# A change to a kernel

A Trainium2 kernel in Tile. Each change is traced through the code before it is run; then its result is given, and at the end why.

## The inputs

From the reference program:

~~~python
D_MODEL = 1024
BATCH = 1
SEQ = 512
DEPTH = 1
D_MIX = D_MODEL
N_HEADS = 8
N_KV_HEADS = 2
HEAD_DIM = 64
D_ATTN = N_HEADS * HEAD_DIM
D_KV = N_KV_HEADS * HEAD_DIM
WINDOW = 128
BLOCK = 128
D_GMLP = D_MIX - D_ATTN
CHUNK = 128
N_GMLP_GROUPS = 8
GMLP_GROUP_DIM = D_GMLP // N_GMLP_GROUPS
D_IN = D_ATTN + 2 * D_KV + 2 * D_GMLP
N_EXPERTS = 16
CAPACITY_FACTOR = 2
D_FF_EXPERT = 2816
EPS = 1e-6
MASK_VALUE = -1e30
kernel_name = "hymba_ec_hybrid_encoder_block"
_drawn_inputs = setup_inputs
def setup_inputs(seed: int = 0) -> dict:
    key = jax.random.key(seed)
    ks = jax.random.split(key, 24)
    nrm = jax.random.normal
    L, D = DEPTH, D_MODEL
    return {
        "x": nrm(ks[0], (BATCH, SEQ, D), jnp.float32),
        "c": nrm(ks[1], (BATCH, D), jnp.float32),
        "w_ada": nrm(ks[2], (L, D, 6 * D), jnp.float32) * (0.5 * D ** -0.5),
        "b_ada": 0.01 * nrm(ks[3], (L, 6 * D), jnp.float32),
        "norm_pre_mix": 1.0 + 0.1 * nrm(ks[4], (L, D), jnp.float32),
        "norm_post_mix": 1.0 + 0.1 * nrm(ks[5], (L, D), jnp.float32),
        "w_in": nrm(ks[6], (L, D, D_IN), jnp.float32) * D ** -0.5,
        "sink": 0.5 * nrm(ks[7], (L, N_HEADS), jnp.float32),
        "sgu_ln_g": 1.0 + 0.1 * nrm(ks[8], (L, D_GMLP), jnp.float32),
        "sgu_ln_b": 0.01 * nrm(ks[9], (L, D_GMLP), jnp.float32),
        "w_s": nrm(ks[10], (L, N_GMLP_GROUPS, CHUNK, CHUNK), jnp.float32) * CHUNK ** -0.5,
        "b_s": 1.0 + 0.1 * nrm(ks[11], (L, N_GMLP_GROUPS, CHUNK), jnp.float32),
        "norm_out_attn": 1.0 + 0.1 * nrm(ks[12], (L, D_ATTN), jnp.float32),
        "norm_out_gmlp": 1.0 + 0.1 * nrm(ks[13], (L, D_GMLP), jnp.float32),
        "w_out": nrm(ks[14], (L, D_MIX, D), jnp.float32) * D_MIX ** -0.5,
        "norm_pre_ffn": 1.0 + 0.1 * nrm(ks[15], (L, D), jnp.float32),
        "norm_post_ffn": 1.0 + 0.1 * nrm(ks[16], (L, D), jnp.float32),
        "w_router": nrm(ks[17], (L, D, N_EXPERTS), jnp.float32) * D ** -0.5,
        "w_gate": nrm(ks[18], (L, N_EXPERTS, D, D_FF_EXPERT), jnp.float32) * D ** -0.5,
        "w_up": nrm(ks[19], (L, N_EXPERTS, D, D_FF_EXPERT), jnp.float32) * D ** -0.5,
        "w_down": nrm(ks[20], (L, N_EXPERTS, D_FF_EXPERT, D), jnp.float32) * D_FF_EXPERT ** -0.5,
    }
def setup_inputs(seed=0):
    import zlib
    import numpy as np
    out = dict(_drawn_inputs(seed))
    spreads = {}
    factors = {'sink': 6.305, 'sgu_ln_b': 17.039}
    for name, (base, spread) in spreads.items():
        noise = np.random.default_rng([zlib.crc32(name.encode()), seed]).standard_normal(out[name].shape)
        drawn = base * np.exp(spread * noise) if base else spread * noise
        out[name] = __import__('jax').numpy.asarray(drawn.astype(out[name].dtype))
    for name, factor in factors.items():
        out[name] = (out[name] * factor).astype(out[name].dtype)
    return out
~~~

## The kernel

This version passes the check below. Parts that the changes do not touch are left out, as marked.

~~~python
from contextlib import ExitStack
import concourse.bass as bass
import concourse.tile as tile
from concourse import mybir
from concourse._compat import with_exitstack
F32 = mybir.dt.float32
F32R = mybir.dt.float32r
BF16 = mybir.dt.bfloat16
I32 = mybir.dt.int32
AF = mybir.ActivationFunctionType
OP = mybir.AluOpType
P = 128
S, D = 512, 1024
NB = S // P
KD = D // P
NH, NKV, HD = 8, 2, 64
DA = NH * HD
DKV = NKV * HD
DG = D - DA
NG = 8
DIN = DA + 2 * DKV + 2 * DG
NE = 16
FF = 2816
# ... lines 24 to 34 stand in the diff
                  sgu_ln_b, w_s, b_s, norm_out_attn, norm_out_gmlp, w_out, norm_pre_ffn,
                  norm_post_ffn, w_router, w_gate, w_up, w_down, out):
    nc = tc.nc
    cp = ctx.enter_context(tc.tile_pool(name="cp", bufs=1))
# ... lines 39 to 46 stand in the diff
        return cp.tile([P] + shape, dt, name=name, tag=f"place{i}")
    def bank(name="b"):
# ... lines 49 to 70 stand in the diff
        for h in range(2):
            t = slot([FF], name="qtr")
            if q == 0:
                a = t[:, :2048].rearrange("p (k s w) -> p k s w", k=8, s=2)
                for k in range(KD):
                    nc.sync.dma_start(a[:, k], ada[:, k, 0:2, h * P:(h + 1) * P])
            else:
                a = t[:, :2048].rearrange("p (k s w) -> p k s w", k=4, s=2)
                for k in range(4):
                    nc.sync.dma_start(a[:, k], ada[:, h * 4 + k, 0:2, q * 256:(q + 1) * 256])
# ... lines 81 to 89 stand in the diff
                          norm_out_attn[0, g * 256:(g + 1) * 256].rearrange("(j d) -> j d", d=HD))
    np1 += 4
    nsink = wk.tile([P, NH], F32, name="nsink")
    nc.sync.dma_start(nsink, sink.to_broadcast([P, NH]))
    wr = cp.tile([P, KD, NE], F32, name="wr")
    nc.sync.dma_start(wr, w_router[0].rearrange("(k p) e -> p k e", p=P))
    sgu = wk.tile([P, 2 * D], F32, name="sgu")
    wsT, lng, lnb = sgu[:, :D].rearrange("p (g t) -> p g t", g=NG), sgu[:, D:D + DG], sgu[:, D + DG:]
    nc.sync.dma_start(lng, sgu_ln_g.to_broadcast([P, DG]))
# ... lines 99 to 126 stand in the diff
        dist, neg = t2k([3 * P]), t2k([3 * P])
        nc.gpsimd.iota(dist, pattern=[[1, 3 * P]], base=-P, channel_multiplier=-1,
                       allow_small_or_imprecise_dtypes=True)
        nc.gpsimd.tensor_scalar(neg, dist, -1.0, 0.0, op0=OP.mult, op1=OP.add)
# ... lines 131 to 137 left out
    def rsqrt(dst, v, n):
        i = rs.tile([P, n], I32, name="rs_i", tag=f"rs_i{n}")
        nc.vector.tensor_scalar(i, v.bitcast(I32), 1, None, op0=OP.logical_shift_right)
        nc.vector.tensor_scalar(i, i, -1.0, float(0x5F3759DF), op0=OP.mult, op1=OP.add)
        h = rs.tile([P, n], F32, name="rs_h", tag=f"rs_h{n}")
        nc.vector.tensor_scalar(h, v, -0.5, None, op0=OP.mult)
        y = i.bitcast(F32)
        t = rs.tile([P, n], F32, name="rs_t", tag=f"rs_t{n}")
        for r in range(3):
            nc.vector.tensor_tensor(t, y, y, op=OP.mult)
            nc.vector.tensor_tensor(t, t, h, op=OP.mult)
            o = dst if r == 2 else rs.tile([P, n], F32, name="rs_y", tag=f"rs_y{n}")
            nc.vector.scalar_tensor_tensor(o, t, 1.5, y, op0=OP.add, op1=OP.mult)
            y = o
    def sumsq(dst, src, junk):
        nc.scalar.activation(junk, src, AF.Square, accum_out=dst)
    def rms(src, n, junk, dst=None):
        parts = src if isinstance(src, list) else [src]
        ss = rs.tile([P, len(parts)], F32, name="ss", tag=f"ss{len(parts)}")
        for i, p in enumerate(parts):
            sumsq(ss[:, i:i + 1], p, junk[:, :p.shape[1]])
        if len(parts) > 1:
            nc.vector.tensor_tensor(ss[:, 0:1], ss[:, 0:1], ss[:, 1:2], op=OP.add)
        v = rs.tile([P, 1], F32, name="vv")
        nc.vector.tensor_scalar(v, ss[:, 0:1], 1.0 / n, EPS, op0=OP.mult, op1=OP.add)
        r = rs.tile([P, 1], F32, name="rr", bufs=4) if dst is None else dst
        rsqrt(r, v, 1)
        return r
    pc = [cp.tile([P, 64], F32, name=f"pc{i}") for i in range(2)]
    def pcol(nm, k, n=1):
        i, r = col[nm]
        return pc[i][:, r + k:r + k + n]
    def param_cols(i, n):
        p = bank("pp")
        nc.tensor.transpose(p[:, :n], prm[:n, i], ident[:n, :n])
        nc.vector.tensor_copy(pc[i][:, :n], p[:, :n])
    param_cols(0, np0)
    cs = cp.tile([P, 8], F32, name="cs")
    nc.scalar.activation(cs, pcol("c", 0, 8), AF.Silu)
    for o in (8, 32):
        nc.vector.tensor_scalar(pcol("ba", o, 8), pcol("ba", o, 8), 1.0, None, op0=OP.add)
    junk = wk.tile([P, D], BF16, name="junk")
# ... lines 180 to 217 stand in the diff
        return pt[:, :n].rearrange("p (q j z) -> p q j z", j=4, z=32)[:, :, :, 0]
    def mod1_cols(q):
# ... lines 220 to 227 stand in the diff
    def mod1_first(k):
        pm = bank("pm")
        for kk in range(0, KD, 2):
            for j in range(4):
# ... lines 232 to 238 stand in the diff
        nc.vector.tensor_tensor(s1[:, k:k + 1], s1[:, k:k + 1], pcol("npm", k), op=OP.mult)
# ... lines 240 to 250 stand in the diff
    def mm3(o, ah, al, bh, bl, start, stop):
        nc.tensor.matmul(o, ah, bh, start=start, stop=False)
        nc.tensor.matmul(o, ah, bl, start=False, stop=False)
        nc.tensor.matmul(o, al, bh, start=False, stop=stop)
    qkp = [bank("qkp") for _ in range(6)]
    def qkv(k):
        w = qtr[k][1]
        wh, wl = wparts()
        vh, vl = wparts()
        split(wh[:, :512].rearrange("p (j g d) -> p g j d", g=2, j=4),
              wl[:, :512].rearrange("p (j g d) -> p g j d", g=2, j=4),
              w[:, :512].rearrange("p (g j d) -> p g j d", g=2, j=4))
        split(vh[:, :256], vl[:, :256], w[:, 512:])
# ... lines 264 to 271 stand in the diff
    modulate(1)
    for q in range(1, 4):
# ... lines 274 to 286 stand in the diff
        nc.scalar.activation(qT[:, m], qkp[m], AF.Copy, scale=-HD ** -0.5)
    v_sb = wk.tile([P, NB, DKV], F32, name="v_sb")
    vT = t2k([S])
    nc.vector.tensor_copy(vT, qkp[5])
    pv = bank("pv")
    for b in range(NB):
        nc.tensor.transpose(pv[:, b * P:(b + 1) * P], vT[:, b * P:(b + 1) * P], ident)
    nc.vector.tensor_copy(v_sb.rearrange("p b d -> p (b d)"), pv)
    vn = place(0, [NB, DG], F32, "vn")
    us = []
    probs, po = {}, {}
    def attn_scores(n, j):
# ... lines 299 to 305 stand in the diff
        for g in range(2):
            h = g * 4 + j
            sp = bank("sp")
            nc.tensor.matmul(sp[:, :w], qT[g * 64:(g + 1) * 64, j, n * P:(n + 1) * P],
                             kT[g * 64:(g + 1) * 64, k0 * P:k1 * P], start=True, stop=True)
            nc.vector.tensor_tensor_reduce(out=pr[:, g, :w], in0=sp[:, :w], in1=bias[:, h, off:off + w],
                                           scale=1.0, scalar=nsink[:, h:h + 1], op0=OP.add, op1=OP.min,
# ... lines 313 to 319 left out
    def attn_out(n, j):
        k0, k1 = max(0, n - 1), min(NB, n + 2)
        w = (k1 - k0) * P
        if j == 0:
            po[n] = bank("po")
        pT = []
        for g in range(2):
            pt = bank("ptr")
            for i in range(k1 - k0):
                nc.tensor.transpose(pt[:, i * P:(i + 1) * P], probs[n, j][:, g, i * P:(i + 1) * P], ident)
            pT.append(t2k([3 * P]))
            if g:
                nc.vector.tensor_copy(pT[g][:, :w], pt[:, :w])
            else:
                nc.scalar.activation(pT[g][:, :w], pt[:, :w], AF.Copy)
        for i in range(k1 - k0):
            for g in range(2):
                nc.tensor.matmul(po[n][g * HD:(g + 1) * HD, j * P:(j + 1) * P], v_sb[:, k0 + i, g * HD:(g + 1) * HD],
                                 pT[g][:, i * P:(i + 1) * P], start=(i == 0), stop=(i == k1 - k0 - 1))
    mix = {}
# ... lines 340 to 344 left out
    va = cp.tile([P, NB], F32, name="va")
    def attn_end(n):
        mh, ml = mix_parts(n, 0)
        nc.scalar.activation(mh, po[n], AF.Copy)
        nc.vector.tensor_tensor(ml, po[n], mh.bitcast(F32), op=OP.subtract)
        sq = t2k([S])
        nc.scalar.activation(sq, po[n], AF.Square)
        p = bank("pva")
# ... lines 353 to 361 stand in the diff
        nc.vector.bn_aggr(mv, st)
        nc.vector.tensor_scalar(mv[:, 1:2], mv[:, 1:2], EPS, None, op0=OP.add)
        r = rs.tile([P, 1], F32, name="rln")
        rsqrt(r, mv[:, 1:2], 1)
        nc.vector.tensor_scalar(v, v, mv[:, 0:1], r, op0=OP.subtract, op1=OP.mult)
        nc.gpsimd.tensor_tensor(v, v, lng, op=OP.mult)
        nc.gpsimd.tensor_tensor(v, v, lnb, op=OP.add)
    def spatial():
        for g in range(0, NG, 2):
            pz = bank("pz")
            for r in range(2):
                nc.tensor.matmul(pz[:, r * 256:(r + 1) * 256], wsT[:, g + r], vn[:, :, (g + r) * 64:(g + r + 1) * 64],
                                 start=True, stop=True)
            for r in range(2):
                u = us[0][:, :, (g + r) * 64:(g + r + 1) * 64]
                nc.vector.scalar_tensor_tensor(u, pz[:, r * 256:(r + 1) * 256].rearrange("p (b c) -> p b c", b=NB),
                                               pcol("bs", g + r), u, op0=OP.add, op1=OP.mult)
    def gmlp(b):
        z = us[0][:, b]
        vg = rs.tile([P, 1], F32, name="vg")
        sumsq(vg, z, junk[:, :DG])
        nc.vector.tensor_scalar(vg, vg, 1.0 / DG, EPS, op0=OP.mult, op1=OP.add)
        nc.vector.tensor_tensor(vg, vg, va[:, b:b + 1], op=OP.mult)
        r = rs.tile([P, 1], F32, name="rr", bufs=4)
        rsqrt(r, vg, 1)
        nc.vector.tensor_scalar(z, z, r, va[:, b:b + 1], op0=OP.mult, op1=OP.mult)
        p = bank("mx")
        for k in range(4):
            nc.tensor.transpose(p[:, k * P:(k + 1) * P], z[:, k * P:(k + 1) * P], ident)
        mh, ml = mix_parts(b, 1)
        nc.scalar.activation(mh, p, AF.Copy)
        nc.vector.tensor_tensor(ml, p, mh.bitcast(F32), op=OP.subtract)
# ... lines 394 to 439 stand in the diff
            for k in range(4):
                kk = i * 4 + k
# ... lines 442 to 498 stand in the diff
                r0 = g * 256 + kk * P
                nc.sync.dma_start(t[g * HD:(g + 1) * HD], w_out[0, r0:r0 + P, :].rearrange("(j d) f -> d j f", d=HD))
        else:
            nc.sync.dma_start(t, rows_of(w_out[0, kk * 256:(kk + 1) * 256, :]))
# ... lines 503 to 527 stand in the diff
            sumsq(ss[:, hf:hf + 1], py[hf], jk[:, cc])
            nc.vector.tensor_tensor(t[:, cc], py[hf], G0[:, cc], op=OP.mult)
        v = rs.tile([P, 1], F32, name="vy")
        nc.vector.tensor_scalar(v, va[:, b:b + 1], EPS * D, ss[:, 0:1], op0=OP.mult, op1=OP.add)
        nc.vector.tensor_scalar(v, v, ss[:, 1:2], 1.0 / D, op0=OP.add, op1=OP.mult)
        r = rs.tile([P, 1], F32, name="rr", bufs=4)
        rsqrt(r, v, 1)
        xb = x_sb[:, b]
        nc.vector.scalar_tensor_tensor(xb, t, r, xb, op0=OP.mult, op1=OP.add)
    def affinity(b):
        xb = x_sb[:, b]
        jk = wk.tile([P, D], BF16, name="jk")
        hT = wk.tile([P, KD, P], F32, name="hT")
        for i in range(2):
            p = bank("ph")
            for k in range(4):
                nc.tensor.transpose(p[:, k * P:(k + 1) * P], xb[:, (i * 4 + k) * P:(i * 4 + k + 1) * P], ident)
            pv = p.rearrange("p (k t) -> p k t", k=4)
            if i:
                nc.vector.tensor_copy(hT[:, 4:8], pv)
            else:
# ... lines 549 to 558 stand in the diff
        sm = rs.tile([P, 1], F32, name="sm")
        nc.scalar.activation(lg, lg, AF.Exp, bias=mx, accum_out=sm)
# ... lines 561 to 588 stand in the diff
        for b in range(NB):
            nc.tensor.transpose(p[:, b * P:(b + 1) * P], afs[:, b, e:e + 1].to_broadcast([P, P]), ident)
        rank = rs.tile([P, NB], F32, name="rank")
        for b in range(NB):
            o = (NB - 1 - b) * P
            nc.vector.scalar_tensor_tensor(scr, p, afs[:, b, e:e + 1], before[:, o:o + S],
                                           op0=OP.subtract, op1=OP.is_gt, accum_out=rank[:, b:b + 1])
        nc.vector.tensor_tensor(oh, iota64.unsqueeze(1).to_broadcast([P, NB, CAP]),
# ... lines 597 to 611 stand in the diff
            nc.tensor.matmul(pgc[:, 0:1], oh2[:, b].rearrange("p a c -> p (a c)"), aff[:, b, e:e + 1],
                             start=(b == 0), stop=(b == NB - 1))
        gc = rs.tile([P, 1], F32, name="gc")
        nc.vector.tensor_copy(gc, pgc[:, 0:1])
        GC[e] = gc
        po = bank("pot")
        for b in range(NB):
            nc.tensor.transpose(po[:, b * P:(b + 1) * P], oh2[:, b].rearrange("p a c -> p (a c)"), ident)
        ot = otb[e % 2]
        nc.scalar.activation(ot, po, AF.Copy)
        OT[e] = ot
    NW = [512, 512, FH - 1024]
    def up_proj(e, w):
        pb = [bank("pf") for _ in range(3)]
        for k in range(KD):
            t = chunk(w[0, e, k * P:(k + 1) * P, :])
            for n in range(3):
                for h in range(2):
                    o = h * FH + n * 512
# ... lines 631 to 640 stand in the diff
            nc.vector.tensor_tensor(hs, pu[n][:, :NW[n]], hs, op=OP.mult)
        hv = hid.rearrange("p (c j) -> p j c", j=NJ)
        for j0 in range(0, NJ, 4):
            n = min(4, NJ - j0)
            p = bank("pht")
# ... lines 646 to 651 stand in the diff
            for q in range(4):
                t = chunk(wd[:, q * FF:(q + 1) * FF])
                o = q * FF
                while o < (q + 1) * FF:
                    j, r = divmod(o, D)
                    dh, c0 = divmod(r, 512)
                    n = min(512 - c0, (q + 1) * FF - o)
                    nc.tensor.matmul(pd[dh * 64:(dh + 1) * 64, c0:c0 + n], hT[:, j, h * CAP:(h + 1) * CAP],
                                     t[:, o - q * FF:o - q * FF + n], start=(h == 0 and j == 0),
                                     stop=(h == 1 and j == NJ - 1))
                    o += n
        nc.vector.tensor_scalar(oe, pd, GC[e], None, op0=OP.mult)
        if e == 0:
            Y.extend(place(i, [2, D], F32, "y") for i in range(2))
        for b in range(NB):
            for dh in range(2):
# ... lines 668 to 692 stand in the diff
_OUTS = [((1, 512, 1024), 'float32')]
def kernel(**inputs):
    import numpy as _np
# ... lines 696 to 701 left out
    for name in _INS:
        a = _np.ascontiguousarray(inputs[name])
        arrays[f"in_{name}_dram"] = a
        args.append(nc.dram_tensor(f"in_{name}_dram", a.shape, _mybir.dt.from_np(a.dtype), kind="ExternalInput").ap())
    for i, (shape, dtype) in enumerate(_OUTS):
        dt = _mybir.dt.from_np(_np.dtype(dtype))
        args.append(nc.dram_tensor(f"out_{i}_dram", shape, dt, kind="ExternalOutput").ap())
# ... lines 709 to 713 left out
~~~

## The check

Each version is built for the chip and then run in the instruction-level simulator with its race detector on. The run must end, and the outputs must be finite and agree with the reference within bounds. A version can fail by a data race, a semaphore race, a deadlock, NaN or inf, wrong values, a read of memory that it has not written, or a refusal by the build. The simulator fills memory that was never written with NaN and refuses most reads of bytes that still belong to an earlier tile. Tile gives a tile its slot at its first write; tiles of one tag take their slots in the order in which the code first writes them, while other ready work may be reordered; a deadlock over slots is found when the kernel is built. The race detector takes semaphore waits and drains, with what follows from them, as order. Queue order serves between TensorE's matmuls and transposes, except in the row-tile case below; on another engine it does not order a compute instruction's write after an earlier compute instruction's read, whatever the distance. It also counts as data races, when nothing orders them, two engines on one PSUM bank and 32-partition quadrant, reads included; two matmuls from different row tiles of one tiling mode into one bank and quadrant; and two Pool instructions in which different Q7 cores both read or both write the same 16 partitions, the cores being counted from each operand's start partition. A wait on an engine's compute instruction covers its earlier compute instructions. Most reads of SBUF or PSUM bytes last written under another tensor's name are refused, padding included.

## Change 1, to the kernel above

~~~diff
--- before.py
+++ after.py
@@ -24,11 +24,10 @@
 FH = FF // 2
 CAP = 2 * S // NE
 EPS = 1e-6
-N1, N2 = 6, 7
+N1, N2, N3 = 6, 2, 4
 _SET = dict(dynamic_dma_scratch_size=1024)
 NJ = FH // P
-ORDER = ("A0 g0 g1 A1 g2 m0 g3 m1 B0 g4 m2 g5 m3 A2 g6 m4 g7 m5 V0 V1 V2 V3 B1 u0 m6 u1 m7 A3 u2 n0 u3 n1 "
-         "B2 u4 n2 u5 n3 u6 u7 U0 U1 U2 U3 S B3 Z0 Z1 Z2 Z3")
+LAG = 4
 TINY = 2.0 ** -126
 @with_exitstack
 def encoder_block(ctx, tc, x, c, w_ada, b_ada, norm_pre_mix, norm_post_mix, w_in, sink, sgu_ln_g,
@@ -39,8 +38,11 @@
     rs = ctx.enter_context(tc.tile_pool(name="rs", bufs=2))
     sl = ctx.enter_context(tc.tile_pool(name="sl", bufs=N1))
     ps = ctx.enter_context(tc.tile_pool(name="ps", bufs=8, space=bass.MemoryType.PSUM))
-    pre = ExitStack()
-    wk = pre.enter_context(tc.tile_pool(name="wk", bufs=1))
+    def phase(name, side, bufs=1):
+        st = ExitStack()
+        return st, st.enter_context(tc.tile_pool(name=name, bufs=bufs, side=side, reuse_waits="tile"))
+    closeL, left = phase("left", "left")
+    closeR, wk = phase("right", "right")
     def slot(shape, name="s"):
         return sl.tile([P] + shape, F32, name=name, tag="slot")
     def place(i, shape, dt, name):
@@ -49,22 +51,21 @@
         return ps.tile([P, 512], F32, name=name, tag="bank")
     def rows_of(ap):
         return ap.rearrange("(k p) f -> p k f", p=P)
+    def by_row(v):
+        return v.rearrange("(k p) -> k p", p=P)
+    prm = wk.tile([P, 2, P], F32, name="prm")
+    col = {}
+    def params(i, lst):
+        row = 0
+        for nm, ap, n in lst:
+            nc.sync.dma_start(prm[row:row + n, i], ap)
+            col[nm] = (i, row)
+            row += n
+        return row
+    np0 = params(0, (("c", by_row(c[0]), 8), ("ba", by_row(b_ada[0]), 48), ("npm", by_row(norm_pre_mix[0]), 8)))
     x_sb = cp.tile([P, NB, D], F32, name="x_sb")
     for b in range(NB):
         nc.sync.dma_start(x_sb[:, b, :], x[0, b * P:(b + 1) * P, :])
-    prm = wk.tile([P, 2, P], F32, name="prm")
-    col = {}
-    def params(i, queue, lst):
-        row = 0
-        for nm, ap, n in lst:
-            queue.dma_start(prm[row:row + n, i], ap)
-            col[nm] = (i, row)
-            row += n
-        return row
-    def by_row(v):
-        return v.rearrange("(k p) -> k p", p=P)
-    np0 = params(0, nc.scalar, (("c", by_row(c[0]), 8), ("ba", by_row(b_ada[0]), 48),
-                                ("npm", by_row(norm_pre_mix[0]), 8)))
     ada = w_ada[0].rearrange("(k p) (m f) -> p k m f", p=P, m=6)
     qtr = []
     for q in range(4):
@@ -81,9 +82,8 @@
             kk = 2 * q + h
             nc.sync.dma_start(t[:, 2048:], w_in[0, kk * P:(kk + 1) * P, 0:768])
             qtr.append((a, t[:, 2048:]))
-    np1 = params(1, nc.sync, (("npf", by_row(norm_pre_ffn[0]), 8), ("pom", by_row(norm_post_mix[0]), 8),
-                              ("pof", by_row(norm_post_ffn[0]), 8), ("nog", by_row(norm_out_gmlp[0]), 4),
-                              ("bs", b_s[0], 8)))
+    np1 = params(1, (("npf", by_row(norm_pre_ffn[0]), 8), ("pom", by_row(norm_post_mix[0]), 8),
+                     ("pof", by_row(norm_post_ffn[0]), 8), ("nog", by_row(norm_out_gmlp[0]), 4), ("bs", b_s[0], 8)))
     col["noa"] = (1, np1)
     for g in range(2):
         nc.sync.dma_start(prm[np1:np1 + 4, 1, g * HD:(g + 1) * HD],
@@ -99,28 +99,31 @@
     nc.sync.dma_start(lnb, sgu_ln_b.to_broadcast([P, DG]))
     wst = slot([NG, P], name="wst")
     nc.sync.dma_start(wst, w_s[0].rearrange("g t s -> t g s"))
-    def load_win(lo):
-        ts = []
-        for i in range(2):
-            t = slot([4, 512], name="wi")
-            nc.sync.dma_start(t, rows_of(w_in[0, i * 512:(i + 1) * 512, lo:lo + 512]))
-            ts.append(t)
-        return ts
+    w_gu = {}
+    def load_gu(s, i):
+        lo = 1280 if s == "g" else 768
+        t = slot([4, 512], name="wi")
+        nc.sync.dma_start(t, rows_of(w_in[0, i * 512:(i + 1) * 512, lo:lo + 512]))
+        w_gu[s, i] = t
+    load_gu("g", 0)
+    load_gu("g", 1)
     ident = cp.tile([P, P], F32, name="ident")
     nc.gpsimd.memset(ident, 0.0)
     nc.gpsimd.affine_select(out=ident, in_=ident, compare_op=OP.not_equal, fill=1.0, base=0,
                             pattern=[[-1, P]], channel_multiplier=1)
+    ones = cp.tile([P, 1], F32, name="ones")
+    nc.gpsimd.memset(ones, 1.0)
     iota64 = cp.tile([P, CAP], F32, name="iota64")
     nc.gpsimd.iota(iota64, pattern=[[1, CAP]], base=0, channel_multiplier=0,
                    allow_small_or_imprecise_dtypes=True)
-    ones = cp.tile([P, 1], F32, name="ones")
-    nc.gpsimd.memset(ones, 1.0)
     before = cp.tile([P, 3 * P + S], BF16, name="before")
     nc.gpsimd.memset(before, 0.0)
     nc.gpsimd.affine_select(out=before, in_=before, compare_op=OP.is_ge, fill=-TINY, base=-3 * P,
                             pattern=[[1, 3 * P + S]], channel_multiplier=-1)
-    nt2 = 4
-    bias = wk.tile([P, NH, 3 * P], BF16, name="bias")
+    bias = left.tile([P, NH, 3 * P], BF16, name="bias")
+    wsp = cp.tile([P, KD, 32], F32, name="wsp")
+    nc.gpsimd.memset(wsp, 0.0)
+    fold = cp.tile([P, NE], F32, name="fold")
     def t2k(shape, dt=F32, name="t2"):
         return wk.tile([P] + shape, dt, name=name, tag="t2", bufs=4)
     def make_bias():
@@ -180,38 +183,33 @@
     ssx = cp.tile([P, NB], F32, name="ssx")
     rx = cp.tile([P, NB], F32, name="rx")
     xT = [place(i, [4, S], F32, "xT") for i in range(2)]
-    for b in range(NB):
-        sumsq(ssx[:, b:b + 1], x_sb[:, b], junk)
-        if b % 2:
-            bb = slice(b - 1, b + 1)
-            nc.vector.tensor_scalar(ssx[:, bb], ssx[:, bb], 1.0 / D, EPS, op0=OP.mult, op1=OP.add)
-            rsqrt(rx[:, bb], ssx[:, bb], 2)
-    def x_cols():
-        for b in range(NB):
-            for i in range(2):
-                xr = t2k([S])
-                nc.vector.tensor_scalar(xr, x_sb[:, b, i * S:(i + 1) * S], rx[:, b:b + 1], None, op0=OP.mult)
-                p = bank()
-                for k in range(4):
-                    nc.tensor.transpose(p[:, k * P:(k + 1) * P], xr[:, k * P:(k + 1) * P], ident)
-                o, v = xT[i][:, :, b * P:(b + 1) * P], p.rearrange("p (k t) -> p k t", k=4)
-                if i:
-                    nc.vector.tensor_copy(o, v)
-                else:
-                    nc.scalar.activation(o, v, AF.Copy)
+    rxb = wk.tile([P, S], F32, name="rxb")
+    def x_cols(b):
+        for i in range(2):
+            p = bank()
+            for k in range(4):
+                kk = i * 4 + k
+                nc.tensor.transpose(p[:, k * P:(k + 1) * P], x_sb[:, b, kk * P:(kk + 1) * P], ident)
+            o, v = xT[i][:, :, b * P:(b + 1) * P], p.rearrange("p (k t) -> p k t", k=4)
+            nc.vector.tensor_copy(o, v)
+    def x_norm():
+        nc.vector.tensor_scalar(ssx, ssx, 1.0 / D, EPS, op0=OP.mult, op1=OP.add)
+        rsqrt(rx, ssx, NB)
+        p = bank("rxp")
+        for b in range(NB):
+            nc.tensor.transpose(p[:, b * P:(b + 1) * P], rx[:, b:b + 1].to_broadcast([P, P]), ident)
+        nc.scalar.activation(rxb, p, AF.Copy)
     s1 = cp.tile([P, 8], F32, name="s1")
     sh1 = cp.tile([P, 8], F32, name="sh1")
     hhp = [place(2 + i, [4, S], F32R, "hh") for i in range(2)]
     hlp = [place(4 + i, [4, S], F32R, "hl") for i in range(2)]
     hh = [hhp[k // 4][:, k % 4] for k in range(KD)]
     hl = [hlp[k // 4][:, k % 4] for k in range(KD)]
-    def mod_rows(pm, k, w, n):
+    def mod_rows(pm, k, w, n, first, last):
         for j in range(4):
             nc.tensor.matmul(pm[32 * j:32 * j + 32, :n], cs[:, k:k + 1].to_broadcast([P, 32]), w[:, j],
-                             start=(k == 0), stop=(k == KD - 1), tile_position=(0, 32 * j))
-    def mod_cols(pm, n):
-        rows = wk.tile([P, 512], F32, name="t2", tag="t2", bufs=nt2)
-        nc.vector.tensor_copy(rows[:, :n], pm[:, :n])
+                             start=first, stop=last, tile_position=(0, 32 * j))
+    def mod_cols(rows, n):
         pt = bank("pt")
         for q in range(n // P):
             nc.tensor.transpose(pt[:, q * P:(q + 1) * P], rows[:, q * P:(q + 1) * P], ident)
@@ -220,8 +218,11 @@
         ks = slice(2 * q, 2 * q + 2)
         pm = bank("pm")
         for k in range(KD):
-            mod_rows(pm, k, qtr[2 * q + k // 4][0][:, k % 4].rearrange("p s (q w) -> p (s q) w", q=2), P)
-        m = mod_cols(pm, P)[:, 0]
+            mod_rows(pm, k, qtr[2 * q + k // 4][0][:, k % 4].rearrange("p s (q w) -> p (s q) w", q=2), P,
+                     k == 0, k == KD - 1)
+        rows = rs.tile([P, P], F32, name="rows")
+        nc.vector.tensor_copy(rows, pm[:, :P])
+        m = mod_cols(rows, P)[:, 0]
         nc.vector.tensor_tensor(s1[:, ks], m[:, 2:4], pcol("ba", 8 + 2 * q, 2), op=OP.add)
         nc.vector.tensor_tensor(s1[:, ks], s1[:, ks], pcol("npm", 2 * q, 2), op=OP.mult)
         nc.vector.tensor_tensor(sh1[:, ks], m[:, 0:2], pcol("ba", 2 * q, 2), op=OP.add)
@@ -232,7 +233,9 @@
                 nc.tensor.matmul(pm[32 * j:32 * j + 32, :P], cs[:, kk + j % 2:kk + j % 2 + 1].to_broadcast([P, 32]),
                                  qtr[k][0][:, kk + j % 2, j // 2], start=(kk == 0), stop=(kk == KD - 2),
                                  tile_position=(0, 32 * j))
-        m = mod_cols(pm, P)[:, 0]
+        rows = rs.tile([P, P], F32, name="rows")
+        nc.vector.tensor_copy(rows, pm[:, :P])
+        m = mod_cols(rows, P)[:, 0]
         ms = rs.tile([P, 2], F32, name="ms")
         nc.vector.reduce_sum(ms, m.rearrange("p (s r) -> p s r", s=2), axis=mybir.AxisListType.X)
         nc.vector.tensor_tensor(s1[:, k:k + 1], ms[:, 1:2], pcol("ba", 8 + k), op=OP.add)
@@ -240,11 +243,11 @@
         nc.vector.tensor_tensor(sh1[:, k:k + 1], ms[:, 0:1], pcol("ba", k), op=OP.add)
     def modulate(k):
         hf = t2k([S])
-        nc.scalar.activation(hf, xT[k // 4][:, k % 4], AF.Identity, scale=s1[:, k:k + 1], bias=sh1[:, k:k + 1])
-        nc.vector.tensor_copy(hh[k], hf)
-        nc.vector.tensor_tensor(hl[k], hf, hh[k].bitcast(F32), op=OP.subtract)
+        nc.vector.scalar_tensor_tensor(hf, xT[k // 4][:, k % 4], s1[:, k:k + 1], rxb, op0=OP.mult, op1=OP.mult)
+        nc.scalar.activation(hh[k], hf, AF.Identity, bias=sh1[:, k:k + 1])
+        nc.vector.scalar_tensor_tensor(hl[k], hf, sh1[:, k:k + 1], hh[k].bitcast(F32), op0=OP.add, op1=OP.subtract)
     def wparts():
-        return (wk.tile([P, 640], F32R, name="wh", bufs=3), wk.tile([P, 640], F32R, name="wl", bufs=3))
+        return (left.tile([P, 640], F32R, name="wh", bufs=3), left.tile([P, 640], F32R, name="wl", bufs=3))
     def split(hi, lo, src):
         nc.scalar.activation(hi, src, AF.Copy)
         nc.gpsimd.tensor_tensor(lo, src, hi.bitcast(F32), op=OP.subtract)
@@ -264,8 +267,11 @@
         for m in range(6):
             h, l, c0 = (wh, wl, m * P) if m < 4 else (vh, vl, (m - 4) * P)
             mm3(qkp[m], h[:, c0:c0 + P], l[:, c0:c0 + P], hh[k], hl[k], k == 0, k == KD - 1)
+    for b in range(NB):
+        sumsq(ssx[:, b:b + 1], x_sb[:, b], junk)
+        x_cols(b)
+    x_norm()
     mod1_first(0)
-    x_cols()
     modulate(0)
     mod1_first(1)
     qkv(0)
@@ -274,13 +280,16 @@
         qkv(2 * q - 1)
         mod1_cols(q)
         modulate(2 * q)
+        modulate(2 * q + 1)
         qkv(2 * q)
-        modulate(2 * q + 1)
     qkv(KD - 1)
     make_bias()
     param_cols(1, np1)
     nc.vector.tensor_scalar(nsink, nsink, -1.0, None, op0=OP.mult)
-    qk = wk.tile([P, 5, S], F32, name="qk")
+    nc.vector.tensor_tensor(fold, ident[:, 0:16], ident[:, 32:48], op=OP.add)
+    for j in (2, 3):
+        nc.vector.tensor_tensor(fold, fold, ident[:, 32 * j:32 * j + 16], op=OP.add)
+    qk = left.tile([P, 5, S], F32, name="qk")
     qT, kT = qk[:, 0:4], qk[:, 4]
     nc.vector.tensor_copy(kT, qkp[4])
     for m in range(4):
@@ -299,7 +308,7 @@
         k0, k1 = max(0, n - 1), min(NB, n + 2)
         w = (k1 - k0) * P
         off = (k0 - n + 1) * P
-        pr = wk.tile([P, 2, 3 * P + 1], F32, name="pr", bufs=5)
+        pr = wk.tile([P, 2, 3 * P + 1], F32, name="pr", bufs=LAG + 2)
         nc.gpsimd.tensor_copy(pr[:, :, w], nsink.rearrange("p (g j) -> p j g", j=4)[:, j])
         m = rs.tile([P, 2], F32, name="am", bufs=3)
         dn = rs.tile([P, 2], F32, name="dn", bufs=3)
@@ -353,9 +362,8 @@
         for j in range(4):
             nc.tensor.matmul(p[:, 0:1], sq[:, j * P:(j + 1) * P], ones, start=(j == 0), stop=(j == 3))
         nc.vector.tensor_scalar(va[:, n:n + 1], p[:, 0:1], 1.0 / DA, EPS, op0=OP.mult, op1=OP.add)
-    def gate_v(b, p):
+    def gate_norm(b):
         v = vn[:, b]
-        nc.scalar.activation(v, p, AF.Gelu_apprx_tanh)
         st = rs.tile([P, 6], F32, name="st")
         nc.vector.bn_stats(st, v)
         mv = rs.tile([P, 2], F32, name="mv")
@@ -394,46 +402,39 @@
     G0 = cp.tile([P, D], F32, name="G0")
     mods = cp.tile([P, 4, 8], F32, name="mods")
     g1c, sh2, s2, g2c = (mods[:, i] for i in range(4))
-    acc = {}
-    def mod2a(k):
-        if k == 0:
-            acc[0] = bank("pm2")
-        t = slot([4, 512], name="ada2")
-        nc.sync.dma_start(t, w_ada[0, k * P:(k + 1) * P, 2048:4096].rearrange("p (j w) -> p j w", j=4))
-        mod_rows(acc[0], k, t, 512)
-        if k == KD - 1:
-            m = mod_cols(acc[0], 512)
-            for i, o in ((0, 16), (1, 24)):
-                nc.vector.tensor_tensor(mods[:, i].rearrange("p (j q) -> p q j", j=2), m[:, :, 2 * i:2 * i + 2],
-                                        pcol("ba", o, 8).rearrange("p (j q) -> p q j", j=2), op=OP.add)
+    racc = cp.tile([P, 256], F32, name="racc")
+    rb = cp.tile([P, NE], F32, name="rb")
+    def mod2(i, kk):
+        t = slot([2, 4, 256], name="ada2")
+        nc.sync.dma_start(t.rearrange("p k j w -> p k (j w)"), ada[:, 2 * kk:2 * kk + 2, 2 + i])
+        pm = bank("pm2")
+        for r in range(2):
+            mod_rows(pm, kk * 2 + r, t[:, r], 256, r == 0, r == 1)
+        if kk == 0:
+            nc.vector.tensor_copy(racc, pm[:, :256])
+        else:
+            nc.vector.tensor_tensor(racc, pm[:, :256], racc, op=OP.add)
+        if kk < 3:
+            return
+        m = mod_cols(racc, 256)
+        nc.vector.tensor_tensor(mods[:, i].rearrange("p (j q) -> p q j", j=4), m,
+                                pcol("ba", 16 + 8 * i, 8).rearrange("p (j q) -> p q j", j=4), op=OP.add)
+        if i == 0:
             nc.vector.tensor_tensor(g1c, g1c, pcol("pom", 0, 8), op=OP.mult)
             spread(G0, g1c)
-    def mod2b(i, kk):
-        if kk == 0:
-            acc[i] = bank("pm3")
-        t = slot([2, 4, 256], name="ada3")
-        for r in range(2):
-            k = kk * 2 + r
-            nc.sync.dma_start(t[:, r], w_ada[0, k * P:(k + 1) * P, 2048 + i * 1024:3072 + i * 1024]
-                              .rearrange("p (j w) -> p j w", j=4))
-        for r in range(2):
-            mod_rows(acc[i], kk * 2 + r, t[:, r], 256)
-        if kk == 3:
-            m = mod_cols(acc[i], 256)
-            nc.vector.tensor_tensor(mods[:, i].rearrange("p (j q) -> p q j", j=4), m,
-                                    pcol("ba", 16 + 8 * i, 8).rearrange("p (j q) -> p q j", j=4), op=OP.add)
-            if i == 3:
-                nc.vector.tensor_tensor(g2c, g2c, pcol("pof", 0, 8), op=OP.mult)
-                return
+        elif i == 2:
             nc.vector.tensor_tensor(s2, s2, pcol("npf", 0, 8), op=OP.mult)
             pb = bank("pb")
             for k in range(KD):
-                nc.tensor.matmul(pb[:, :NE], sh2[:, k:k + 1].to_broadcast([P, P]), wr[:, k],
-                                 start=(k == 0), stop=(k == KD - 1))
+                mod_rows_c(pb, sh2[:, k:k + 1], wr[:, k], k == 0, k == KD - 1)
             nc.vector.tensor_copy(rb, pb[:, :NE])
-            nc.vector.tensor_tensor(ws, wr, s2.unsqueeze(2).to_broadcast([P, KD, NE]), op=OP.mult)
-    rb = cp.tile([P, NE], F32, name="rb")
-    ws = cp.tile([P, KD, NE], F32, name="ws")
+            nc.vector.tensor_tensor(wsp[:, :, :NE], wr, s2.unsqueeze(2).to_broadcast([P, KD, NE]), op=OP.mult)
+        elif i == 3:
+            nc.vector.tensor_tensor(g2c, g2c, pcol("pof", 0, 8), op=OP.mult)
+    def mod_rows_c(pm, colv, w, first, last):
+        for j in range(4):
+            nc.tensor.matmul(pm[32 * j:32 * j + 32, :NE], colv.to_broadcast([P, 32]), w, start=first, stop=last,
+                             tile_position=(0, 32 * j))
     def spread(dst, cols):
         for i in range(2):
             p = bank("spr")
@@ -442,57 +443,43 @@
                 nc.tensor.matmul(p[:, k * P:(k + 1) * P], cols[:, kk:kk + 1].to_broadcast([P, P]), ident,
                                  start=True, stop=True)
             nc.scalar.activation(dst[:, i * 512:(i + 1) * 512], p, AF.Copy)
-    wu_wg = {"g": load_win(1280), "u": load_win(768)}
     pacc = {}
     def unit(s, k):
         if k == 0:
             pacc[s] = [bank("p" + s) for _ in range(NB)]
         wh, wl = (w[:, :512] for w in wparts())
-        split(wh, wl, wu_wg[s][k // 4][:, k % 4])
+        split(wh, wl, w_gu[s, k // 4][:, k % 4])
         for b in range(NB):
             t = slice(b * P, (b + 1) * P)
             mm3(pacc[s][b], hh[k][:, t], hl[k][:, t], wh, wl, k == 0, k == KD - 1)
-    def A(n):
-        for j in range(4):
-            attn_scores(n, j)
-    def B(n):
-        for j in range(4):
-            attn_out(n, j)
-        attn_end(n)
+    def gelu(s, dst):
+        for b in range(NB):
+            nc.scalar.activation(dst[:, b], pacc[s][b], AF.Gelu_apprx_tanh)
     for i in range(2):
         p = bank()
         for g in range(4):
             nc.tensor.transpose(p[:, g * P:(g + 1) * P], wst[:, i * 4 + g], ident)
         nc.scalar.activation(wsT[:, i * 4:(i + 1) * 4], p.rearrange("p (g t) -> p g t", g=4), AF.Copy)
-    def step(s):
-        if s[0] in "gu":
-            unit(s[0], int(s[1]))
-        elif s[0] == "m":
-            mod2a(int(s[1]))
-        elif s[0] == "n":
-            mod2b(2, int(s[1]))
-        elif s[0] == "A":
-            A(int(s[1]))
-        elif s[0] == "B":
-            B(int(s[1]))
-        elif s[0] == "V":
-            gate_v(int(s[1]), pacc["g"][int(s[1])])
-        elif s[0] == "U":
-            if not us:
-                us.append(place(4, [NB, DG], F32, "us"))
-            nc.scalar.activation(us[0][:, int(s[1])], pacc["u"][int(s[1])], AF.Gelu_apprx_tanh)
-        elif s[0] == "S":
-            spatial()
-        elif s[0] == "Z":
-            gmlp(int(s[1]))
-    for s in ORDER.split():
-        step(s)
-    pre.close()
-    pre = ExitStack()
-    wk = pre.enter_context(tc.tile_pool(name="wk2", bufs=1))
-    nt2 = 1
+    def B(i):
+        attn_out(i // 4, i % 4)
+        if i % 4 == 3:
+            attn_end(i // 4)
+    for i in range(16):
+        attn_scores(i // 4, i % 4)
+        if i >= LAG:
+            B(i - LAG)
+        if i in (4, 6):
+            load_gu("u", (i - 4) // 2)
+        if i < 12:
+            mod2(i // 4, i % 4)
+        unit("gu"[i // 8], i % 8)
+        if i == 7:
+            gelu("g", vn)
+        if 8 <= i < 12:
+            gate_norm(i - 8)
+    closeL.close()
     wo = []
-    for kk in range(4):
+    def out_weights(kk, pool):
         t = slot([2, D], name="wo")
         if kk < 2:
             for g in range(2):
@@ -503,25 +490,33 @@
         for r in range(2):
             k = kk * 2 + r
             g = pcol("noa", k) if k < 4 else pcol("nog", k - 4)
-            hi = wk.tile([P, D], F32R, name="woh", bufs=8)
-            lo = wk.tile([P, D], F32R, name="wol", bufs=8)
+            hi = pool.tile([P, D], F32R, name="woh", bufs=4)
+            lo = pool.tile([P, D], F32R, name="wol", bufs=4)
             nc.scalar.activation(hi, t[:, r], AF.Copy, scale=g)
-            nc.vector.scalar_tensor_tensor(lo, t[:, r], g, hi.bitcast(F32), op0=OP.mult, op1=OP.subtract)
+            if r == 0:
+                nc.gpsimd.tensor_scalar(t[:, r], t[:, r], g, 0.0, op0=OP.mult, op1=OP.add)
+                nc.gpsimd.tensor_tensor(lo, t[:, r], hi.bitcast(F32), op=OP.subtract)
+            else:
+                nc.vector.scalar_tensor_tensor(lo, t[:, r], g, hi.bitcast(F32), op0=OP.mult, op1=OP.subtract)
             wo.append((hi, lo))
     aff = cp.tile([P, NB, NE], F32, name="aff")
     afs = cp.tile([P, NB, NE], F32, name="afs")
     r2 = cp.tile([P, NB], F32, name="r2")
-    def project(b):
-        py = [bank("py") for _ in range(2)]
+    pyb = {}
+    def project(b, k0, k1):
+        if k0 == 0:
+            pyb[b] = [bank("py") for _ in range(2)]
+        for hf in range(2):
+            cc = slice(hf * 512, (hf + 1) * 512)
+            for k in range(k0, k1):
+                wh, wl = wo[k]
+                t = slice(k % 4 * P, (k % 4 + 1) * P)
+                mm3(pyb[b][hf], mix[b, k // 4][:, 0, t], mix[b, k // 4][:, 1, t], wh[:, cc], wl[:, cc],
+                    k == 0, k == KD - 1)
+    def residual(b):
+        py = pyb[b]
         jk = wk.tile([P, D], BF16, name="jk")
         ss = rs.tile([P, 2], F32, name="ss")
-        for hf in range(2):
-            cc = slice(hf * 512, (hf + 1) * 512)
-            for k in range(KD):
-                wh, wl = wo[k]
-                t = slice(k % 4 * P, (k % 4 + 1) * P)
-                mm3(py[hf], mix[b, k // 4][:, 0, t], mix[b, k // 4][:, 1, t], wh[:, cc], wl[:, cc],
-                    k == 0, k == KD - 1)
         t = wk.tile([P, D], F32, name="t", bufs=2)
         for hf in range(2):
             cc = slice(hf * 512, (hf + 1) * 512)
@@ -549,10 +544,16 @@
                 nc.scalar.activation(hT[:, 0:4], pv, AF.Copy)
         rms(xb, D, jk, r2[:, b:b + 1])
         pl = bank("pl")
-        for k in range(KD):
-            nc.tensor.matmul(pl[:, :NE], hT[:, k], ws[:, k], start=(k == 0), stop=(k == KD - 1))
+        for r in range(2):
+            for j in range(4):
+                nc.tensor.matmul(pl[32 * j:32 * j + 32, :P], wsp[:, 4 * r + j], hT[:, 4 * r + j], start=(r == 0),
+                                 stop=(r == 1), tile_position=(0, 32 * j))
+        lt = rs.tile([P, P], F32, name="rows")
+        nc.vector.tensor_copy(lt, pl[:, :P])
+        pl2 = bank("pl2")
+        nc.tensor.matmul(pl2[:, :NE], lt, fold, start=True, stop=True)
         lg = rs.tile([P, NE], F32, name="lg")
-        nc.vector.scalar_tensor_tensor(lg, pl[:, :NE], r2[:, b:b + 1], rb, op0=OP.mult, op1=OP.add)
+        nc.vector.scalar_tensor_tensor(lg, pl2[:, :NE], r2[:, b:b + 1], rb, op0=OP.mult, op1=OP.add)
         mx = rs.tile([P, 1], F32, name="mx")
         nc.vector.reduce_max(mx, lg, axis=mybir.AxisListType.X)
         nc.vector.tensor_scalar(mx, mx, -1.0, None, op0=OP.mult)
@@ -561,28 +562,59 @@
         nc.vector.reciprocal(sm, sm)
         nc.vector.tensor_scalar(aff[:, b], lg, sm, None, op0=OP.mult)
         nc.vector.tensor_scalar(afs[:, b], aff[:, b], 2.0 ** 24, None, op0=OP.mult)
+    closeL, left = phase("outL", "left")
+    us.append(place(4, [NB, DG], F32, "us"))
+    gelu("u", us[0])
+    B(16 - LAG)
+    out_weights(0, left)
+    out_weights(1, left)
+    for i in range(17 - LAG, 16):
+        B(i)
+    spatial()
+    for b in range(2):
+        project(b, 0, 4)
     for b in range(NB):
-        project(b)
-        if b:
-            affinity(b - 1)
-        mod2b(3, b)
-    affinity(NB - 1)
-    pre.close()
-    s2p = ctx.enter_context(tc.tile_pool(name="s2p", bufs=N2))
+        gmlp(b)
+    closeR.close()
+    closeR, wk = phase("outR", "right")
+    out_weights(2, wk)
+    out_weights(3, wk)
+    project(0, 4, KD)
+    residual(0)
+    mod2(3, 0)
+    project(1, 4, KD)
+    affinity(0)
+    residual(1)
+    mod2(3, 1)
+    project(2, 0, KD)
+    mod2(3, 2)
+    affinity(1)
+    residual(2)
+    mod2(3, 3)
+    project(3, 0, KD)
+    affinity(2)
+    residual(3)
+    affinity(3)
+    closeL.close()
+    closeR.close()
+    s2p = ctx.enter_context(tc.tile_pool(name="s2p", bufs=N2, side="left", reuse_waits="tile"))
+    s3p = ctx.enter_context(tc.tile_pool(name="s3p", bufs=N3, side="right", reuse_waits="tile"))
     nch = [0]
-    def chunk(ap):
-        i = nch[0] % (N1 + N2)
+    def chunk(ap, shape=(FF,)):
+        i = nch[0] % (N1 + N2 + N3)
         nch[0] += 1
-        t = (sl if i < N1 else s2p).tile([P, FF], F32, name="w", tag="slot")
-        nc.sync.dma_start(t, ap)
+        t = (sl if i < N1 else s2p if i < N1 + N2 else s3p).tile([P] + list(shape), F32, name="w", tag="slot")
+        for o, i in zip([t[:, h] for h in range(len(ap))], ap) if isinstance(ap, list) else [(t, ap)]:
+            nc.sync.dma_start(o, i)
         return t
     t0, t1, t2, t3 = (place(i, [2048], F32, "ex") for i in (4, 5, 2, 3))
     hid, scr = t0[:, :FH], t0[:, 1536:2048]
     hT, oe = t1[:, :FH].rearrange("p (j t) -> p j t", j=NJ), t1[:, 1536:2048]
-    xsb = [t2[:, i * S:(i + 1) * S].rearrange("p (k c) -> p k c", k=KD) for i in range(2)]
+    xsb = [t2[:, i * S:(i + 1) * S] for i in range(2)]
     otb = [t2[:, (2 + i) * S:(3 + i) * S] for i in range(2)]
     oh, ohr = (t3[:, i * 256:(i + 1) * 256].rearrange("p (b c) -> p b c", b=NB) for i in range(2))
     oh2 = t3[:, S:2 * S].rearrange("p (b a c) -> p b a c", b=NB, a=2)
+    G1 = t3[:, D:]
     XS, GC, OT, Y = {}, {}, {}, []
     def route(e):
         p = bank("rt")
@@ -597,15 +629,20 @@
                                 rank.unsqueeze(2).to_broadcast([P, NB, CAP]), op=OP.is_equal)
         nc.vector.tensor_tensor(ohr, oh, r2.unsqueeze(2).to_broadcast([P, NB, CAP]), op=OP.mult)
         px = bank("px")
-        for k in range(KD):
-            for b in range(NB):
-                nc.tensor.matmul(px[:, k * CAP:(k + 1) * CAP], x_sb[:, b, k * P:(k + 1) * P], ohr[:, b],
+        for b in range(NB):
+            for h in range(2):
+                nc.tensor.matmul(px[h * CAP:(h + 1) * CAP, :], ohr[:, b], x_sb[:, b, h * S:(h + 1) * S],
                                  start=(b == 0), stop=(b == NB - 1))
-        xs = xsb[e % 2]
-        nc.vector.tensor_tensor(xs, px.rearrange("p (k c) -> p k c", k=KD),
-                                s2.unsqueeze(2).to_broadcast([P, KD, CAP]), op=OP.mult)
-        nc.vector.tensor_tensor(xs, xs, sh2.unsqueeze(2).to_broadcast([P, KD, CAP]), op=OP.add)
-        XS[e] = xs
+        nc.scalar.activation(scr, px, AF.Copy)
+        pt = bank("pxt")
+        for q in range(4):
+            nc.tensor.transpose(pt[:, q * P:(q + 1) * P], scr[:, q * P:(q + 1) * P], ident)
+        xs = xsb[e % 2].rearrange("p (h q c) -> p h q c", h=2, q=4)
+        def chan(v):
+            return v.rearrange("p (h q) -> p h q", h=2).unsqueeze(3).to_broadcast([P, 2, 4, CAP])
+        nc.vector.tensor_tensor(xs, pt.rearrange("p (q h c) -> p h q c", q=4, h=2), chan(s2), op=OP.mult)
+        nc.vector.tensor_tensor(xs, xs, chan(sh2), op=OP.add)
+        XS[e] = xsb[e % 2].rearrange("p (k c) -> p k c", k=KD)
         nc.gpsimd.tensor_copy(oh2, oh.unsqueeze(2).to_broadcast([P, NB, 2, CAP]))
         pgc = bank("pgc")
         for b in range(NB):
@@ -631,10 +668,11 @@
                     nc.tensor.matmul(pb[n][h * 64:(h + 1) * 64, :NW[n]], XS[e][:, k], t[:, o:o + NW[n]],
                                      start=(k == 0), stop=(k == KD - 1))
         return pb
-    def expert(e):
+    def hidden(e, between):
         pg = up_proj(e, w_gate)
         for n in range(3):
             nc.scalar.activation(hid[:, n * 512:n * 512 + NW[n]], pg[n][:, :NW[n]], AF.Silu)
+        between()
         pu = up_proj(e, w_up)
         for n in range(3):
             hs = hid[:, n * 512:n * 512 + NW[n]]
@@ -646,6 +684,10 @@
             for j in range(n):
                 nc.tensor.transpose(p[:, j * P:(j + 1) * P], hv[:, j0 + j], ident)
             nc.scalar.activation(hT[:, j0:j0 + n], p.rearrange("p (j t) -> p j t", j=4)[:, :n], AF.Copy)
+    def y_part(b, h):
+        return Y[b // 2][:, b % 2, h * 512:(h + 1) * 512]
+    def expert(e, between):
+        hidden(e, between)
         pd = bank("pd")
         for h in range(2):
             wd = w_down[0, e, h * FH:(h + 1) * FH, :].rearrange("(p j) d -> p (j d)", j=NJ)
@@ -668,25 +710,50 @@
                 p = bank("pys")
                 nc.tensor.matmul(p, OT[e][dh * 64:(dh + 1) * 64, b * P:(b + 1) * P], oe[dh * 64:(dh + 1) * 64, :],
                                  start=True, stop=True)
-                yb = Y[b // 2][:, b % 2, dh * 512:(dh + 1) * 512]
+                yb = y_part(b, dh)
                 if e == 0:
                     nc.vector.tensor_copy(yb, p)
                 else:
                     nc.vector.tensor_tensor(yb, p, yb, op=OP.add)
+    def last_expert(e):
+        hidden(e, lambda: None)
+        fin = [(s2p if i else s3p).tile([P, 2, D], F32, name="fin", tag="slot") for i in range(2)]
+        ssf = rs.tile([P, 2, NB], F32, name="ssf")
+        wd = w_down[0, e].rearrange("(h p j) d -> p h j d", h=2, j=NJ)
+        for dh in range(2):
+            ds = slice(dh * 512, (dh + 1) * 512)
+            pd = bank("pd")
+            for j0 in range(0, NJ, 2):
+                n = min(2, NJ - j0)
+                t = chunk([wd[:, h, j0:j0 + n, ds] for h in range(2)], [2, n, 512])
+                for j in range(n):
+                    for h in range(2):
+                        nc.tensor.matmul(pd[h * CAP:(h + 1) * CAP, :], hT[:, j0 + j, h * CAP:(h + 1) * CAP],
+                                         t[:, h, j], start=(j0 + j == 0), stop=(j0 + j == NJ - 1))
+            nc.vector.tensor_scalar(oe, pd, GC[e], None, op0=OP.mult)
+            for b in range(NB):
+                p = bank("pys")
+                nc.tensor.matmul(p, OT[e][:, b * P:(b + 1) * P], oe, start=True, stop=True)
+                yb = y_part(b, dh)
+                nc.vector.tensor_tensor(yb, p, yb, op=OP.add)
+                sumsq(ssf[:, dh, b:b + 1], yb, scr)
+                nc.gpsimd.tensor_tensor(fin[b // 2][:, b % 2, ds], yb, G1[:, ds], op=OP.mult)
+        for i in range(2):
+            v = rs.tile([P, 2], F32, name="vf")
+            nc.vector.tensor_tensor(v, ssf[:, 0, 2 * i:2 * i + 2], ssf[:, 1, 2 * i:2 * i + 2], op=OP.add)
+            nc.vector.tensor_scalar(v, v, 1.0 / D, EPS, op0=OP.mult, op1=OP.add)
+            r = rs.tile([P, 2], F32, name="rf")
+            rsqrt(r, v, 2)
+            for b in (2 * i, 2 * i + 1):
+                f = fin[i][:, b % 2]
+                nc.vector.scalar_tensor_tensor(f, f, r[:, b % 2:b % 2 + 1], x_sb[:, b], op0=OP.mult, op1=OP.add)
+                nc.sync.dma_start(out[0, b * P:(b + 1) * P, :], f)
     route(0)
-    for e in range(NE):
-        if e + 1 < NE:
-            route(e + 1)
-        expert(e)
-    G1 = s2p.tile([P, D], F32, name="G1", tag="slot")
-    spread(G1, g2c)
-    for b in range(NB):
-        t = s2p.tile([P, D], F32, name="fin", tag="slot")
-        y = Y[b // 2][:, b % 2]
-        r = rms(y, D, t)
-        nc.vector.scalar_tensor_tensor(t, y, r, G1, op0=OP.mult, op1=OP.mult)
-        nc.vector.tensor_tensor(t, t, x_sb[:, b], op=OP.add)
-        nc.sync.dma_start(out[0, b * P:(b + 1) * P, :], t)
+    for e in range(NE - 1):
+        expert(e, lambda: route(e + 1))
+        if e == 0:
+            spread(G1, g2c)
+    last_expert(NE - 1)
 _INS = ['x', 'c', 'w_ada', 'b_ada', 'norm_pre_mix', 'norm_post_mix', 'w_in', 'sink', 'sgu_ln_g', 'sgu_ln_b',
         'w_s', 'b_s', 'norm_out_attn', 'norm_out_gmlp', 'w_out', 'norm_pre_ffn', 'norm_post_ffn', 'w_router',
         'w_gate', 'w_up', 'w_down']
~~~

### Trace

1. Hunks, in order.
- Constants: N1,N2,N3 = 6,2,4; LAG = 4.
- Pools: `left`, `right` with `side`, `reuse_waits="tile"`.
- `prm` loads move to sync, ahead of `x_sb`; `load_gu` takes tag `slot`.
- `bias` to `left`; new `wsp`, `fold`.
- `x_cols` transposes raw x; `x_norm` builds `rxb`; `mod_rows` takes first/last; `rows` in `rs`.
- `modulate` rewritten; `wh`/`wl`, `qk` to `left`; order around `qkv` changed.
- `pr` bufs 6; `gate_norm`; `mod2` with `racc`; `mod_rows_c`.
- 16-trip loop replaces ORDER.
- `out_weights`, `project`, `residual` split; column-tiled router through `pl`, `pl2`.
- Phases `outL`/`outR`; `s2p`, `s3p`; `G1` inside `t3`.
- Gather in `route` via `scr`, `pxt`; `hidden(e, between)`; `last_expert`.

2. PSUM tag `bank`, 8 slots, qkv phase. `qkp` holds 6 from `qkv(0)`. `mod1_cols` uses `pm`, released by the `rows` copy, then `pt`: at most 2. `x_cols` and `rxp` come before `qkp`'s first write. Total 8, fits.

3. Banks in the loop. `pacc["g"]` holds 4 for trips 0 to 7 until `gelu("g", vn)`; `pacc["u"]` from trip 8. `po[n]` lives from `B(4n)` to `attn_end`. That is 5 long-lived. `sp`, `ptr`, `pm2`, `pt`, `spr`, `pb`, `pva` are each drained by readers that need no later bank. Three slots rotate. After the loop `gelu("u")` frees 4; `po[3]` closes at `B(15)`; `pyb[0]`, `pyb[1]` hold 4 while `gmlp` takes `mx` one at a time. Later `project(2)` follows `residual(1)`, so at most 4 are held beside `affinity`'s short banks. No cycle.

4. Tag `slot`, 6 slots. Eight `qtr`, then `wst`, g0, g1. `qtr[6]` needs `qtr[0]` freed by `mod1_first(0)` and `split` in `qkv(0)`, which need nothing later. `mod1_cols(3)` reads `qtr[6]`, `qtr[7]`; `qtr[7]` needs `qtr[1]`, freed by `qkv(1)`, written before. In the loop: `wst` is freed by its transposes; g0 lives to trip 3, g1 to trip 7; u0 from 4, u1 from 6. At trip 6: g1, u0, u1 and one `ada2`, 4 slots. `ada2` is 2·4·256 = 2048 floats, under FF. Fits.

5. `pr`: scores of trip i are written before `B(i-4)`, so 5 are live against 6. `woh`/`wol`: 4 tiles per pool against `bufs=4`, all live, exact.

6. SBUF, prologue. `sl` 6×11264 = 67584. `cp`: `x_sb` 16384, six places 49152, `G0` 4096, `before` 1792, `racc` 1024, `wsp` 1024, `wr` 512, `ident` 512, small tiles about 1800: about 76300. `left`: `bias` 6144, `wh`+`wl` 15360, `qk` 10240 = 31744. `right`: `prm` 1024, `sgu` 8192, `t2` 8192, `junk` 2048, `rxb` 2048, `v_sb` 2048, `pr` 6×3080 ≈ 18500, about 42100, plus the mix tiles. The sum is about 217700 before `rs` (about 3300) against 229376 − 1024 = 228352. The Trainium skill, SBUF — State Buffer, gives 224 KiB per partition. Headroom is near 7000 bytes. `mix_parts` (lines 340 to 344) is left out, so the total cannot be closed. With `outL` at 32768 the sum grows by 1024 only.

7. Expert phase: 12 slots × 11264 = 135168 against 13 before; `cp` grows about 2 KiB. Smaller overall.

8. Lifetimes across `closeR.close()`. Readers of `right` tiles (`junk`, `sgu`, `v_sb`, `pr`) end with `gmlp`. `project(b, …)` reads `mix[b, ·]` after the close. The passing code also read `mix` after `pre.close()`, so `mix` is not in `wk`, and it drops out of the `right` sum of step 6. If `mix` uses `place` tags with one buffer, the timing of its first write matters: `mix[0,0]` is now written at trip 7 (`B(3)`), while `hh`/`hl` (places 2 to 5) are read until trip 15, `vn` (place 0) is first written at trip 7 after it, and `xT` place 1 is free after `modulate(7)`. ORDER ran `B0` before `g4` and `V0`, `B1` before `u0`, `B2` before `u4`: `B0` is ahead of `vn` in both, but these writes now come later among the units that read `hh` and `hl`. New: `project(0,0,4)` before `gmlp`, reading only `mix[b,0]`, written by `attn_end`. The defining lines are unseen.

9. `us` = place 4, written after `unit("u",7)`, the last reader of `hlp[0]` being trip 11. Closed.

10. `modulate`: hf = xT·s1·rxb; `rxb[p, t]` = rx of token t through the transpose of the broadcast column. hh = hf + sh1 rounded, hl = (hf + sh1) − hh. Same value as before. `ssx` has all four columns written before `x_norm`.

11. `mod2(i,kk)`: `ada[:, 2kk:2kk+2, 2+i]` is [p, 2, 1024], matching `p k (j w)`. Each `pm2` group starts at r = 0 in its own quadrant. Feature = j·256 + q·128 + p, column 2j+q; `"p (j q) -> p q j", j=4` matches m[p,q,j]. `sh2` (i = 1) finishes at trip 7, before its use at trip 11. The +1 on `ba` columns 32 to 39 belongs to i = 2: 16+16 = 32.

12. Router. `pl` quadrant j gets `wsp[:,4r+j]`ᵀ·`hT`, rows 16 to 31 zero by the memset. `lt` is [128, tokens]. `fold` must sum partitions 32j+e: first add covers j = 0, 1, the loop j = 2, 3. All four present. `rb`: `mod_rows_c` writes all four quadrants, start at k = 0 each. The Trainium skill, PSUM — Partial Sum Buffer, states that a starting matmul clears bits only in the quadrants it writes, so the groups are independent.

13. `route` gather: `px[h·64+c, f]` = feature h·512+f. Halves are separate quadrants, each started at b = 0. Transpose q gives `pt[p, q, h, c]`, feature h·512+q·128+p, k = 4h+q, as `chan` indexes. `scr` is reused after the rank ops; Tile orders it. `scr` = `t0[:,1536:]` is disjoint from `hid` (1408). `route(e+1)` inside `hidden(e)` writes buffers (e+1)%2; `XS[e]`, `OT[e]` stay. `GC` has 2 buffers, 2 live. The lambda is called within its own trip. `pg` is released before `between()`.

14. `G1 = t3[:, 1024:]`, disjoint from `oh`, `ohr`, `oh2` (0 to 1023), written at e = 0 by `spread`, 2×512 columns. `g2c` is complete at `mod2(3,3)`.

15. `last_expert`. Chunks per expert: 8+8+8 = 24, so 360+16 = 376, 376 mod 12 = 4. Twelve down chunks: indices 4,5 (`sl`), 6,7 (`s2p`), 8 to 11 (`s3p`), 0 to 3 (`sl`). dh = 0 takes 4 to 9; `fin[0]` (s3p) and `fin[1]` (s2p) are first written after them; dh = 1 needs two of `s3p`'s three remaining. No starvation. In `chunk`, the reused `i` comes after `t` is chosen. NJ = 11: last n = 1, stop at j = 10. `hT[:, j, h·64…]` pairs with row h·1408 + 11p + j, matching `hv`. `pd` halves hold partial sums over h; `OT[e]` duplicates the one-hot on both halves and `gc` likewise, so the K = 128 matmul adds them. `oe` for dh = 1 is rewritten after tracked reads.

16. Operands. GpSimd touches SBUF only, such as `t`, `hi`, `lo`, `yb`, `G1`, `fin`, all from partition 0. In `out_weights`, r = 0, the in-place scale of `t[:, 0]` follows ScalarE's read, a tracked dependence; lo = t·g − hi. Each VectorE op has one PSUM input. The `pys` matmul in `last_expert` uses all 128 rows, while `expert`'s row tiles keep separate banks.

17. Weighing. No fault follows from printed lines. Residual risks are space (step 6), the new pool arguments, and the unseen `mix_parts`. The riskiest new access is the first write into `outL`/`outR` bytes held by `qk`, `bias` and `pr`; under `reuse_waits="tile"` on those pools each new tile likely still waits for the users of its own bytes, and every new tile there is written before it is read. The forecast is a pass.

Verdict before the run: it passes the check (chance of passing: 62 in 100).

### Result

The version passed the check.

## Why change 1 passed

A near version failed with a data race:

~~~text
PsumBankConflict: PSUM bank conflict (core 0): PE WRITE(pys_7315) and the earlier PE WRITE(pys_7315) both use PSUM bank 5, partitions 0-31, and nothing orders them: the earlier instruction is PE instruction #4176 and engine PE is only synchronized with PE instructions through #4175. PSUM collision: two Tensor Engine matmuls from different row tiles (stationary operands at SBUF partitions 0 and 64, tiling mode 64x128) write the same PSUM bank quadrant (partitions 0-127 and 0-127) without ordering. The PE array runs different row tiles of one tiling mode concurrently; on trn2 this is NRT error 1004 (PSUM_COLLISION) at 4 or more fp32 columns per matmul and silently wrong sums at 1-2 columns.
[cut]
~~~

From that version to this one (the hunks that bear on the fault; one other is left out):

~~~diff
--- before.py
+++ after.py
@@ -719,23 +720,19 @@
         fin = [(s2p if i else s3p).tile([P, 2, D], F32, name="fin", tag="slot") for i in range(2)]
         ssf = rs.tile([P, 2, NB], F32, name="ssf")
+        wd = w_down[0, e].rearrange("(h p j) d -> p h j d", h=2, j=NJ)
         for dh in range(2):
             ds = slice(dh * 512, (dh + 1) * 512)
             pd = bank("pd")
-            for h in range(2):
-                wd = w_down[0, e, h * FH:(h + 1) * FH, ds].rearrange("(p j) d -> p j d", j=NJ)
-                for j0 in range(0, NJ, 4):
-                    j1 = min(j0 + 4, NJ)
-                    t = chunk(wd[:, j0:j1], [j1 - j0, 512])
-                    for j in range(j0, j1):
-                        for q in range(2):
-                            nc.tensor.matmul(pd[q * 64:(q + 1) * 64, :256], hT[:, j, h * CAP:(h + 1) * CAP],
-                                             t[:, j - j0, q * 256:(q + 1) * 256], start=(h == 0 and j == 0),
-                                             stop=(h == 1 and j == NJ - 1))
-            nc.vector.tensor_scalar(oe[:, :256], pd[:, :256], GC[e], None, op0=OP.mult)
+            for j0 in range(0, NJ, 2):
+                n = min(2, NJ - j0)
+                t = chunk([wd[:, h, j0:j0 + n, ds] for h in range(2)], [2, n, 512])
+                for j in range(n):
+                    for h in range(2):
+                        nc.tensor.matmul(pd[h * CAP:(h + 1) * CAP, :], hT[:, j0 + j, h * CAP:(h + 1) * CAP],
+                                         t[:, h, j], start=(j0 + j == 0), stop=(j0 + j == NJ - 1))
+            nc.vector.tensor_scalar(oe, pd, GC[e], None, op0=OP.mult)
             for b in range(NB):
                 p = bank("pys")
-                for q in range(2):
-                    nc.tensor.matmul(p[:, q * 256:(q + 1) * 256], OT[e][q * 64:(q + 1) * 64, b * P:(b + 1) * P],
-                                     oe[q * 64:(q + 1) * 64, :256], start=True, stop=True)
+                nc.tensor.matmul(p, OT[e][:, b * P:(b + 1) * P], oe, start=True, stop=True)
                 yb = y_part(b, dh)
                 nc.vector.tensor_tensor(yb, p, yb, op=OP.add)
~~~

The most fragile place is the scatter into `pys` in `last_expert`. The near version wrote one `p = bank("pys")` twice: `p[:, q * 256:(q + 1) * 256]` with stationary `OT[e][q * 64:(q + 1) * 64, …]`, q = 0 and 1. The message matches this: both writes name `pys_7315`, bank 5, stationaries at partitions 0 and 64, and the earlier write, PE instruction #4176, lies past the last synchronized one, #4175.

The rule is stated by the message and by the Trainium skill, PSUM — Partial Sum Buffer, and the two agree. Different row tiles of one tiling mode must not write one bank and quadrant unordered, even at disjoint columns, while column tiles may share a bank. At 256 columns each, error 1004 would be expected on a chip (not run).

The line that keeps it right is `nc.tensor.matmul(p, OT[e][:, b * P:(b + 1) * P], oe, start=True, stop=True)`: one matmul over all 128 rows per bank. It is possible because `pd[h * CAP:(h + 1) * CAP, :]` now holds one partial sum per h at full width. Those writes are column tiles with 128-row stationaries, each started at `j0 + j == 0`, and the 128-row contraction adds the two halves.

`expert` also uses 64-row tiles, but there `p = bank("pys")` stands inside the `dh` loop, so each row tile has its own bank. The pass settles nothing about the chip.

The trace in hindsight. Step 16's "Each VectorE op has one PSUM input" holds only as "at most one", since the `fold` adds, for example, have none. Step 16 decided it ("uses all 128 rows, while `expert`'s row tiles keep separate banks"), with step 15 on the `pd` halves. Step 17 ranked another access as riskiest and closed it on a guess about `reuse_waits="tile"`.

Step 6 never summed the tighter `outR` phase: `woh`/`wol` 32768, `jk` 2048, `t` 8192 and `hT` 4096 make 47104. With 67584, about 76300, 32768 and about 3300, the total is near 227000 against 228352.

Steps 6 and 8 rested on the left-out `mix_parts`. The result settles the space, the pool arguments and the lifetime of `mix` for the build and the simulator only.

To carry over. When a change adds or regroups matmuls that write one PSUM tile, list the start partition of each stationary operand. Different row tiles of one tiling mode that would write one bank and quadrant need a wait or a drain between them, or separate banks or quadrants, or to become one row tile (such as a single full-height matmul), and disjoint output columns do not protect them.
